# Two-layer trunk: gated delta mixer, retention, gated convolutional feed-forward blocks

A Trainium2 kernel in Tile, and a series of changes to it. Each change is traced through the code, then its result is given.

The kernel runs 1024 tokens of width 1024 through a gated delta layer and a retention layer, each followed by a gated feed-forward block, with modulated layer norms between them. The large matrix products split each float32 operand into a high and a low F32R part and issue three matmuls per tile into PSUM; `strassen` and `proj_gen` cut the large products into seven-product block schemes. `act` and `dve` split operands, evacuate PSUM and normalize rows, `pool` takes some elementwise work, and DMAs on `sp`, `act` and `pool` move weights and the DRAM scratch tensors. Every SBUF and PSUM tile belongs to a tag with a fixed number of slots, which `BUFS` gives for the `sb` pool. The framework's dependency tracking orders accesses to tiles, and manual dependencies pin parts of the PE order.

## The inputs

The reference program's inputs, by name, type and shape:

~~~text
x: float32 [1, 1024, 1024]
c: float32 [1, 1024]
cond_w: float32 [1024, 1024]
cond_b: float32 [1024]
ada_w: float32 [2, 1024, 6144]
ada_b: float32 [2, 6144]
ln_g: float32 [2, 2, 1024]
ln_b: float32 [2, 2, 1024]
ffn_up: float32 [2, 1024, 5632]
ffn_conv_w: float32 [2, 3, 2816]
ffn_conv_b: float32 [2, 2816]
ffn_down: float32 [2, 2816, 1024]
gdn_w_in: float32 [1024, 4112]
gdn_conv_w: float32 [4, 3072]
gdn_a_log: float32 [8]
gdn_dt_bias: float32 [8]
gdn_norm_w: float32 [128]
gdn_w_out: float32 [1024, 1024]
ret_w_in: float32 [1024, 6144]
ret_w_out: float32 [2048, 1024]
gmlp_w_in: float32 [1024, 4096]
gmlp_ln_g: float32 [2048]
gmlp_ln_b: float32 [2048]
gmlp_w_s: float32 [8, 128, 128]
gmlp_b_s: float32 [8, 128]
gmlp_w_out: float32 [2048, 1024]
sb_w_in: float32 [1024, 3072]
sb_w_out: float32 [1024, 1024]
~~~

## The kernel

This version passes the check below. Parts that the changes do not touch are left out, as marked.

~~~python
import math
from contextlib import ExitStack, nullcontext
import numpy as np
import concourse.bass as bass
from concourse import mybir
from concourse._compat import with_exitstack
F32 = mybir.dt.float32
F32R = mybir.dt.float32r
AF = mybir.ActivationFunctionType
ALU = mybir.AluOpType
AX = mybir.AxisListType
P = 128
D = 1024
S = 1024
KT = D // P
HALF = 512
NCH = S // P
GH = 8
RH = 4
F = 2816
NF = F // P
HP = 3000
ABLK = ("11", "12", "22", "S1", "S2", "S3", "S4")
ALPHA = 4.0 ** 0.25
BAL = {"r11": 0, "r12": 0, "r22": 0, "rS1": 0, "rS2": 0, "rS3": 0, "rS4": 0, "rw21": 0, "rwT1": 0, "rwT2": 0, "rwT3": 0, "rwT4": 0, "rn": 0, "rh": 1, "011": 0, "012": 0, "022": 0, "0S1": 0, "0S2": 0, "0S3": 0, "0S4": 0, "0w21": 0, "0wT1": 0, "0wT2": 0, "0wT3": 0, "0wT4": 0, "0n": 1, "0h": 0, "f11": 0, "f12": 0, "f22": 0, "fS1": 0, "fS2": 0, "fS3": 0, "fS4": 0, "fw21": 0, "fwT1": 0, "fwT2": 0, "fwT3": 0, "fwT4": 0, "fn": 1, "fh": 0, "gw": 0, "gh": 0, "gn": 3, "b1": 0, "b2": 0, "b3": 0, "b4": 0, "bT": 0, "ba": 0, "rw11": 0, "rw22": 0, "0w11": 0, "0w22": 0, "fw11": 0, "fw22": 0}
LN_EPS = 1e-5
@with_exitstack
def trunk_kernel(ctx: ExitStack, tc, A):
    nc = tc.nc
    pe, act, dve, pool, sp = nc.tensor, nc.scalar, nc.vector, nc.gpsimd, nc.sync
    cp = ctx.enter_context(tc.tile_pool(name="cp", bufs=1))
    sb = ctx.enter_context(tc.tile_pool(name="sb", bufs=1))
    ps = ctx.enter_context(tc.tile_pool(name="ps", bufs=4, space=bass.MemoryType.PSUM))
    dr = ctx.enter_context(tc.tile_pool(name="dr", bufs=1, space=bass.MemoryType.DRAM))
    BUFS = {"hTa": 8, "hTb": 8, "qkv": 24, "aux": 4, "auh": 8, "lane": 4, "cv": 4, "ada": 1,
            "wr": 2, "wh": 2, "wl": 2, "t2": 3, "sm": 14, "sm2": 6, "st": 8, "s8": 6, "S": 4, "qx": 3, "fs": 1, "xT": 2}
    def tl(tag, shape, dt=F32, name=None):
        return sb.tile(shape, dt, tag=tag, name=name or tag, bufs=BUFS[tag])
    def two(tag, dt=F32, name=None):
        if tag in ("qkv", "auh"):
            return tl(tag, [P, HALF], dt, name), tl(tag, [P, HALF], dt, name)
        t = tl(tag, [P, 2, HALF], dt, name)
        return t[:, 0], t[:, 1]
    def ct(name, shape, dt=F32):
        return cp.tile(shape, dt, tag=name, name=name)
    def acc_tile():
        return ps.tile([P, HALF], F32, tag="acc", name="acc", bufs=4)
    def mm_tile():
        return ps.tile([P, HALF], F32, tag="mm", name="mm", bufs=2)
    def sc_tile():
        return ps.tile([P, HALF], F32, tag="sc", name="sc", bufs=2)
    def acc4():
        return [acc_tile(), acc_tile(), acc_tile(), acc_tile()]
    def bc(ap, n):
        return ap.unsqueeze(2).to_broadcast([ap.shape[0], ap.shape[1], n])
    def bm(ap, n):
        return ap.unsqueeze(1).to_broadcast([ap.shape[0], n, ap.shape[1]])
    def v4(ap):
        return ap.rearrange("p (c f) -> p c f", f=P)
    def flat(ap):
        return ap.rearrange("p a b -> p (a b)")
    def hs(half):
        return slice(half * HALF, (half + 1) * HALF)
    xs = [dr.tile([S, D], F32, tag=f"xs{i}", name=f"xs{i}") for i in range(3)]
    oTd = [dr.tile([GH, P, S], F32, tag="oTd0", name="oTd0")]
    def split(dst_h, dst_l, src, eng=dve):
        act.activation(dst_h, src, AF.Copy)
        eng.tensor_tensor(dst_l, src, dst_h, ALU.subtract)
    anchor = {}
    def after(key):
        return tc.issue_after(anchor[key].ins) if key in anchor else nullcontext()
    def kn(ap):
        return ap.rearrange("p (k n) -> p k n", n=P)
    def load_w(src, tags=("wh", "wl"), raw="wr", eng=dve):
        wr = tl(raw, [P, D])
        anchor["w"] = sp.dma_start(wr, src)
        wh = tl(tags[0], [P, D], F32R, name="wh")
        wl = tl(tags[1], [P, D], F32R, name="wl")
        split(wh, wl, wr, eng)
        return kn(wh), kn(wl)
    def mm3(acc, w, k, hl, first, last, mm=pe.matmul):
        wh, wl = w
        mm(acc, wl[:, k], hl[0], start=first, stop=False)
        mm(acc, wh[:, k], hl[1], start=False, stop=False)
        mm(acc, wh[:, k], hl[0], start=False, stop=last)
    bg = []
    bg_ps = [None]
    bg_tag = ["xT"]
    def bg_step(tile=mm_tile):
        bg_ps[0] = tile
        if bg:
            bg.pop(0)()
    def gemm_feat(src, hT_, step=True):
        w = load_w(src)
        accs = [acc_tile() for _ in hT_]
# ... lines 96 to 115 left out
    def col_sum(a, tile=None):
# ... lines 117 to 119 left out
        return pt
    def by_cols(banks, w, v, k):
        for j, bank in enumerate(banks):
            pe.matmul(bank[:, 0:1], w[:, j * P:(j + 1) * P], v[:, k:k + 1], start=(k == 0), stop=(k == KT - 1))
# ... lines 124 to 139 left out
    def vcol(name):
        a, n = VC[name]
        return vc[:, a:a + n]
# ... lines 143 to 151 left out
    def bias_cols(i, j):
        return ada_b[:, i * 48 + j * 8:i * 48 + j * 8 + 8]
# ... lines 154 to 207 left out
    def fold(i, which, ln_idx):
        sh, sc = vecs[i, 3 * which], vecs[i, 1 + 3 * which]
        g = ln_gc[:, ln_idx * 8:ln_idx * 8 + 8]
        b = ln_bc[:, ln_idx * 8:ln_idx * 8 + 8]
        scale = ct(f"fs{i}{which}", [P, KT])
        shift = ct(f"fh{i}{which}", [P, KT])
        dve.tensor_mul(scale, sc, g)
        dve.tensor_mul(shift, sc, b)
        dve.tensor_add(shift, shift, sh)
        return scale, shift
    def build_one(tag, xts, scale, shift, f, eng=dve):
        pt = mm_tile()
        for t in range(4):
            pe.transpose(pt[:, t * P:(t + 1) * P], xts[t][:, f * P:(f + 1) * P], ident)
        tmp = tl("t2", [P, HALF])
        act.activation(tmp, pt, AF.Identity, bias=shift[:, f:f + 1], scale=scale[:, f:f + 1])
        ht = two(tag, F32R, "hT")
        split(ht[0], ht[1], tmp, eng)
        return ht
    def build_hT(tag, xts, scale, shift, fr=range(KT)):
        return [build_one(tag, xts, scale, shift, f) for f in fr]
    def load_row(src, half, t, key=None, tag="lane"):
        xt = tl(tag, [P, D], name="xt")
        r0 = half * HALF + t * P
        with after(key), after("w" if key is None else None):
            sp.dma_start(xt, src[r0:r0 + P, :])
        return xt
    def mma(acc, t, a, w, first, last, mm):
        sl = slice(t * P, (t + 1) * P)
        mm(acc, a[1][:, sl], w[0], start=first, stop=False)
        mm(acc, a[0][:, sl], w[1], start=False, stop=False)
        mm(acc, a[0][:, sl], w[0], start=False, stop=last)
    def add_row(st, col, xv, c):
        dve.scalar_tensor_tensor(xv, xv, ALPHA, c, ALU.mult, ALU.add, accum_out=st[:, col:col + 1])
    def row_stats(st, xt):
        dve.tensor_tensor(st[:, 2:3], st[:, 0:1], st[:, 1:2], ALU.add)
        dve.tensor_scalar(st[:, 2:3], st[:, 2:3], -1.0 / D, None, ALU.mult)
# ... lines 245 to 248 left out
        pool.tensor_tensor(st[:, 3:4], st[:, 4:5], mhalf[:, 0:1], ALU.pow)
    def row_bn(st, xt, mv):
        dve.bn_aggr(mv[:, 0:2], st)
        dve.tensor_scalar(mv[:, 2:3], mv[:, 1:2], LN_EPS, None, ALU.add)
        pool.tensor_tensor(mv[:, 3:4], mv[:, 2:3], mhalf[:, 0:1], ALU.pow)
    def normalize(xt, st, on_act):
        if on_act:
            dve.tensor_tensor(st[:, 2:3], st[:, 2:3], st[:, 3:4], ALU.mult)
            act.activation(xt, xt, AF.Identity, bias=st[:, 2:3], scale=st[:, 3:4])
        else:
            dve.tensor_scalar(xt, xt, st[:, 2:3], st[:, 3:4], ALU.add, ALU.mult)
    def proj_ln(half, nk, get_hl, wsrc, xsrc, G, key=None, final=None, hooks=(), per=2, tag="lane", done=None):
        hooks = list(hooks)
        xts = []
# ... lines 263 to 267 left out
        stats = [tl("st", [P, 2, 6]) for _ in range(4)]
        def mmt(acc, t, hl, w, kk, first, last):
            sl = slice(t * P, (t + 1) * P)
            wh, wl = w
# ... lines 272 to 315 left out
    def ln_store(half, t, xts, dst, key):
        r0 = half * HALF + t * P
        anchor[key] = act.dma_start(dst[r0:r0 + P, :], xts[t])
    def gain_rows(n, key, tag="auh"):
        return [row_load(A[nm][n:n + 1, :], key, sp, tag) for nm in ("ln_g", "ln_b")]
    xg = [dr.tile([S, D], F32, tag=f"xg{i}", name=f"xg{i}") for i in range(3)]
    def ln_hooks(half, xts, tag, vecs2, out, dst, key, npool=0):
        def build(f):
            out.append(build_one(tag, xts, *vecs2(), f, pool if f < npool else dve))
        return ([lambda f=f: build(f) for f in range(KT)]
                + [lambda t=t: ln_store(half, t, xts, dst, key) for t in range(4)])
    def build_T(B, xts, scale, shift, tags):
        tags = dict(zip(("T1", "T2", "T3", "T4", "22"), tags))
        tags["12"] = tags["T1"]
        for nm in tags:
            B[nm] = [None] * 4
        def put(nm, k, src, eng=dve):
            t = two(tags[nm], F32R, nm)
            split(t[0], t[1], src, eng)
            B[nm][k] = t
        def load(f, tag):
            pt = mm_tile()
            for t in range(4):
                pe.transpose(pt[:, t * P:(t + 1) * P], xts[t][:, f * P:(f + 1) * P], ident)
            tmp = tl(tag, [P, HALF], name="bt")
            act.activation(tmp, pt, AF.Identity, bias=shift[:, f:f + 1], scale=scale[:, f:f + 1])
            return tmp
        def joined(hl):
            pt = mm_tile()
            for n, t in enumerate(hl):
                pe.matmul(pt, ident_r, t, start=n == 0, stop=n == 1)
            return pt
        raw = []
        for k, tg in enumerate((("qkv", "qkv"), ("qkv", "qkv"), ("t2", "t2"), ("t2", "ada"))):
            b12, b22 = load(k, tg[0]), load(4 + k, tg[1])
            put("12", k, b12)
            put("22", k, b22)
            raw.append((b12, b22))
        def rest():
            for k in range(4):
                t1, b22 = raw[k]
                x11 = joined(B["11"][k])
                dve.tensor_sub(b22, b22, t1)
                put("T3", k, b22)
                dve.tensor_add(b22, b22, x11)
                put("T2", k, b22)
                dve.tensor_sub(t1, t1, x11)
                put("T1", k, t1)
                dve.tensor_sub(b22, joined(B["21"][k]), b22)
                put("T4", k, b22)
        return rest
    xin = A["x"]
    gdn_cw = vcol("gdn_conv")
    norm_w = vcol("norm_w")
    def conv_half(tile_idx, acc, half, o, prev):
        raw = tl("cv", [P, 516], name="raw")
        if half == 0:
            pool.memset(raw[:, 0:3], 0.0)
        else:
            pool.tensor_copy(raw[:, 0:3], prev[:, HALF:HALF + 3])
        act.activation(raw[:, 3:515], acc, AF.Copy)
        w = gdn_cw[:, tile_idx * 4:tile_idx * 4 + 4]
        oh = o[half]
        act.activation(oh, acc, AF.Copy, scale=w[:, 3:4])
        for j in range(1, 4):
            dve.scalar_tensor_tensor(oh, raw[:, 3 - j:515 - j], w[:, 3 - j:4 - j], oh, ALU.mult, ALU.add)
# ... lines 382 to 409 left out
    def load_first(n):
        ti = first[n]
        src = A["gdn_wab"] if ti is None else A["gdn_wqkv"][ti]
        ws.append(load_w(src, ("wh", "wl") if n < 2 else ("aux", "aux"), "hTa"))
    def mod_loads(g):
        w = mw[g] = [tl("hTb" if g < 2 else "qkv", [P, HALF] if g > 1 else [P, 2, HALF], name="mvw") for _ in range(4 if g < 2 else 8)]
        for j, t in enumerate(w):
            sp.dma_start(t, A["ada0"][g][:, 2 * j:2 * j + 2] if g < 2 else A["ada0"][g][:, j])
    def mod_cols(g):
        w = mw[g]
        n = 2 * P if g == 0 else HALF
        a = tl("t2", [P, HALF], name="mva")[:, 0:n]
        bank = [sc_tile(), sc_tile()] if g == 0 else None
        for k in range(KT):
            wk = w[k // 2][:, k % 2] if g < 2 else w[k]
            if k == 0:
                dve.tensor_scalar(a, wk[:, 0:n], e[:, 0:1], None, ALU.mult)
            else:
                dve.scalar_tensor_tensor(a, wk[:, 0:n], e[:, k:k + 1], a, ALU.mult, ALU.add)
            if g == 0:
                by_cols(bank, wk[:, n:], e, k)
        pt = mm_tile()
        for j in range(n // P):
            pe.matmul(pt[:, j:j + 1], a[:, j * P:(j + 1) * P], ones[:, 0:1], start=True, stop=True)
        c = slice(2 * g, 2 * g + 2)
        dve.scalar_tensor_tensor(sc1[:, c], pt[:, 0:2], 1.0, bias_cols(0, 1)[:, c], ALU.add, ALU.add)
        if g == 0:
            for j in range(2):
                dve.tensor_add(sh1[:, j:j + 1], bank[j][:, 0:1], bias_cols(0, 0)[:, j:j + 1])
        else:
            dve.tensor_add(sh1[:, c], pt[:, 2:4], bias_cols(0, 0)[:, c])
    xT = {}
    def turn(half, f):
# ... lines 443 to 445 left out
        return pt
    def hold(half, fs):
        for f in fs:
            if half == 0 and f > 3:
                if f % 2 == 0:
                    xT["w"] = tl("wr", [P, 2, HALF], name="xT")
                t = xT["w"][:, f % 2]
            else:
                t = tl("auh" if half else "xT", [P, HALF], name="xT")
            act.activation(t, turn(half, f), AF.Copy)
            xT[half, f] = t
    def first_k(half, f):
        src = xT[half, f] if (half, f) in xT else turn(half, f)
        tmp = tl("t2", [P, HALF])
        act.activation(tmp, src, AF.Identity, bias=sh1[:, f:f + 1], scale=sc1[:, f:f + 1])
        ht = two(("hTa", "hTb")[half], F32R, "hT")
        split(ht[0], ht[1], tmp)
        hT[half].append(ht)
        if accs[half] is None:
            accs[half] = [sc_tile(), sc_tile()] if half else acc4()
        for n, acc in enumerate(accs[half]):
            mm3(acc, ws[n], f, ht, f == 0, f == KT - 1)
    xt = [[tl("lane", [P, 2, HALF], name="xt") for _ in range(4)], [[None, None] for _ in range(4)]]
    xt[0] = [(t[:, 0], t[:, 1]) for t in xt[0]]
    def load_x(half, c):
        for t in range(4):
            if half:
                xt[1][t][c] = tl("auh", [P, HALF], name="xt")
            r0 = half * HALF + t * P
            sp.dma_start(xt[half][t][c], xin[r0:r0 + P, hs(c)])
    mod_loads(0)
    load_x(0, 0)
    load_first(0)
    mod_cols(0)
    hold(0, range(2, 4))
    for n in range(1, 4):
        load_first(n)
    mod_loads(1)
    load_x(0, 1)
    first_k(0, 0)
    first_k(0, 1)
    mod_cols(1)
    hold(0, range(4, 8))
    mod_loads(2)
    load_x(1, 0)
    first_k(0, 2)
    first_k(0, 3)
    mod_cols(2)
    hold(1, range(4))
    mod_loads(3)
    load_x(1, 1)
    first_k(0, 4)
    first_k(0, 5)
    mod_cols(3)
    for f in range(4):
        first_k(1, f)
    first_k(0, 6)
    first_k(0, 7)
    for f in range(4, 8):
        first_k(1, f)
    abh = []
    prevs = {}
    def first_out(n, half, acc):
        ti = first[n]
        if ti is None:
            t = tl("cv", [P, 516], name="ab")
            act.activation(t[:, 0:HALF], acc, AF.Copy)
            abh.append(t)
            return
        if half == 0:
            feats[ti] = two("qkv", F32, "qkv")
        prevs[ti] = conv_half(ti, acc, half, feats[ti], prevs.get(ti))
    for half in range(2):
# ... lines 519 to 524 left out
    def c64(name, dt=F32):
        return ct(name, [P, NCH, GH], dt)
    U, DT, R, St = {}, {}, {}, {}
    cj, ir = {}, {}
    RTX = {}
# ... lines 530 to 532 left out
    def pq(inst, cost):
        if pin[0] is not None:
            tc.add_manual_dep(inst.ins, pin[0].name,
# ... lines 536 to 538 left out
        clk[0] += cost
    def pm(out, lhsT, rhs, start=True, stop=True, cost=0.216, **kw):
        pq(pe.matmul(out, lhsT, rhs, start=start, stop=stop, **kw), cost)
    def ptr(out, src):
        pq(pe.transpose(out, src, ident), 0.109)
    def after_ev(*names):
        return ("ev", names)
    def emit(name, lat=0.0):
        events[name] = clk[0] + lat
# ... lines 548 to 582 left out
    def fx(ti, n):
        return feats[ti][n // 4][:, n % 4 * P:(n % 4 + 1) * P]
    def q4s(q4):
        return slice(q4 * 4, (q4 + 1) * 4)
    free = {"qkv": BUFS["qkv"] - 2 * (len(first) - 1), "lane": 4, "aux": 4, "auh": 8, "t2": 3}
    def take(tag, n):
        while free[tag] < n:
            yield lambda: free[tag] >= n
        free[tag] -= n
    def give(tag, n):
        free[tag] += n
# ... lines 594 to 624 left out
    Ld = dr.tile([GH, P, S], F32, tag="Ld", name="Ld")
# ... lines 626 to 675 left out
    def t_solve(qd_):
# ... lines 677 to 679 left out
        X = tl("lane", [P, 32, 32], name="X")
# ... lines 681 to 686 left out
        Y = tl("lane", [P, 32, 32], name="Y")
        dve.transpose(flat(Y), flat(X))
        T = tl("lane", [P, 32, 32], name="T")
# ... lines 690 to 700 left out
        RX = tl("lane", [P, 32, 32], name="RX")
        dve.transpose(flat(RX), flat(T))
        TP = tl("lane", [P, 32, 32], name="TP")
        act.activation(TP, T.rearrange("p i j -> p j i"), AF.Copy)
        TX = tl("lane", [P, 32, 32], name="TX")
# ... lines 706 to 711 left out
    def rx(h, n):
        return R[h][n // 4][:, n % 4 * P:n % 4 * P + P]
    def dx_(h, n):
        return DT[h, n // 4][:, n % 4 * P:n % 4 * P + P]
    def t_chain(p):
        heads = pairs[p]
        yield after_ev(("T", p // 2), ("Dt", p - 1))
        RX, TX = RTX[p // 2]
# ... lines 720 to 842 left out
    def vrx(h, n):
        return fx(2 * GH + h, n)
# ... lines 845 to 923 left out
    zd = dr.tile([GH, P, S], F32, tag="zd", name="zd")
    def ssq_late(ti):
        yield LAT["ssq"]
        ssq_tile(ti, ptr)
        emit(("f", ti), 1.0)
# ... lines 929 to 976 left out
    LAT = {"kk": 3.05, "ld": 1.14, "g1": 17.30, "gm": 2.50, "mm": 1.81, "T": 4.98, "X": 3.38, "fs": 2.2, "T0": 5.00, "t1": 1.65, "t2": 2.35, "t3": 1.34, "D": 2.67, "s1": 1.60, "s2": 1.22, "s3": 1.26, "tail": 12.31, "ssq": 9.30, "fv": 2.85}
# ... lines 978 to 982 left out
    K, V = GH, 2 * GH
# ... lines 984 to 1014 left out
    def out_hl(raws):
        done = {}
        def get(half, k):
            hl = done.pop((half, k), None)
            if hl is None:
                hl = two("hTb", F32R, "hl")
                split(hl[0], hl[1], raws[k][half])
                if len(raws) == GH:
                    done[half, k] = hl
            return hl
        return get
# ... lines 1026 to 1030 left out
    def strassen(hT0, xts, scale, shift, items, tags=("hTb", "hTb", "qkv", "qkv", "aux"), direct=False, beside=None, spare="lane"):
        B = {"11": hT0[:4], "21": hT0[4:]}
        nblk = [0]
        nacc = [0]
        def mm_on(*a, **kw):
            return pe.matmul(*a, skip_group_check=True, **kw)
        def side(n, s):
            out = []
            for u in items[n][:2]:
                w = load_w(u)
                X = acc_tile()
                for i, b in enumerate((("11", "21"), ("12", "22"))[s]):
                    for k in range(4):
                        mm3(X, w, k + 4 * i, B[b][k], i == 0 and k == 0, i == 1 and k == 3)
                out.append(X)
            return out
        ahead, sinks = [], []
        for n in range(2):
            X = side(n, 0)
            if direct:
                sinks.append(items[n][2]())
                for i in range(2):
                    sinks[n](2 * i, X[i], None)
                continue
            ahead.append([tl("cv", [P, 516], name="ah")[:, 0:HALF] for _ in range(2)])
            for t, x in zip(ahead[n], X):
                act.activation(t, x, AF.Copy)
        rest = build_T(B, xts, scale, shift, tags)
        def block(src):
            n = nblk[0]
            nblk[0] += 1
            t = tl(("wh", "wl")[n % 2], [P, 2, HALF], F32R, name="wb")
            split(t[:, 0], t[:, 1], src)
            return kn(t[:, 0]), kn(t[:, 1])
        def prod(src, b, onto=None):
            w = block(src)
            if onto is None:
                nacc[0] += 1
                acc = (acc_tile, acc_tile, sc_tile)[nacc[0] % 3]()
            else:
                acc = onto
            for k in range(4):
                mm3(acc, w, k, B[b][k], onto is None and k == 0, k == 3, mm_on if onto is not None else pe.matmul)
            return acc
        def psub(x, y, op=ALU.subtract):
            t = mm_tile()
            dve.tensor_tensor(t, x, y, op)
            return t
        def wino(n, sink):
# ... lines 1080 to 1092 left out
            a11, a12, a21, a22 = raws
            def copy_of(X, tag="cv"):
                t = tl(tag, [P, 516] if tag == "cv" else [P, HALF], name="pc")[:, 0:HALF]
                act.activation(t, X, AF.Copy)
                return t
            X = prod(a11, "11")
# ... lines 1099 to 1102 left out
            Z = prod(s1, "T1")
            z5 = copy_of(Z)
            s4 = psub(a12, s2)
            prod(s2, "T2", X)
            u2 = copy_of(X)
            s3 = psub(a11, a21)
            prod(s4, "22", Z)
            sink(1, Z, u2)
            bg_step()
            prod(s3, "T3", X)
            u3 = copy_of(X, "t2")
            sink(3, X, z5)
            sink(2, prod(a22, "T4"), u3)
            bg_step()
        bg_tag[0] = spare
        for n in range(2):
            if not direct:
                sinks.append(items[n][2]())
                for i in range(2):
                    sinks[n](2 * i, ahead[n][i], None)
            X = side(n, 1)
            for i in range(2):
                sinks[n](2 * i + 1, X[i], None)
            if n == 0:
                rest()
            if items[n][3]:
                items[n][3]()
        for n in range(2, len(items)):
            wino(n, items[n][2]())
            if items[n][3]:
                items[n][3]()
        bg_tag[0] = "wr"
        return B
    def ablk_of(src, tag="cv"):
        def ablk(nm, j):
            raw = tl(tag, [P, 516 if tag == "cv" else HALF], name="ar")[:, 0:HALF]
            anchor["w"] = anchor["a"] = sp.dma_start(raw, src[j, ABLK.index(nm)])
            return raw
        return ablk
    def proj_gen(nj, ablk, wsrc, slots, xsrc, G, final, ln_next, tag, ltags, dst, key, mm=pe.matmul, gate=None, gain=None):
        bal = {nm: BAL[ltags[4] + nm] for nm in ABLK + ("w11", "w21", "w22", "wT1", "wT2", "wT3", "wT4", "n", "h")}
        pa = [tl("aux", [P, 2, HALF], name="pa") for _ in range(4)]
        p1 = [pa[t // 2][:, t % 2] for t in range(4)]
# ... lines 1146 to 1148 left out
        C, X, R = {}, {}, {}
# ... lines 1150 to 1157 left out
        def load_b(bn, j):
            if bn not in src:
                return
            if bn == "11":
                t = C[j] = keep("c", j)
            elif bn == "T1":
                t = X[j] = keep("x", j)
            else:
                t = R[bn, j] = tl("qkv", [P, HALF], name="Br")
            m = src[bn]
            anchor["w"] = sp.dma_start(t, wsrc[(m[1] == "2") * 1, j][:, hs((m[0] == "2") * 1)])
# ... lines 1169 to 1184 left out
        def ops(n):
            if n in ready:
                return ready.pop(n)
            p, j = n // nj, n % nj
            an, bn = prods[p][:2]
            early = not gate and p < (7 if final else 5)
            ra, rb = ablk(an, j), bblk(bn, j)
            last = an == "22"
            at = ltags[0] if last and j >= nj - ltags[3] else ("wl", "hTb", "wr")[n % 3] if early else ("wl", "wr")[n % 2]
            wt = (ltags[1] if last and j >= nj - ltags[2] else ("wh", "hTb", "hTb")[n % 3] if early
                  else ("wh", "auh")[n % 2] if gate and p > 1 else "wh")
            a = two(at, F32R, "ab")
            split(a[0], a[1], ra)
            w = two(wt, F32R, "bb")
            split(w[0], w[1], rb)
            if bn == "22":
                dve.tensor_tensor(X[j], rb, X[j], ALU.subtract)
            with after("a"):
                for st in steps[n + ahead:n + ahead + 1]:
                    load_b(*st)
            return a, w
        def ops_ahead(n):
            if n < len(steps) and not (gate and n <= 2 * nj):
                ready[n] = ops(n)
        xts = [[], []]
        stats = [[], []]
        grows = gain_rows(gain[0], key) if gain else None
        def gain_half(n):
            hf, rs = n // 4, slice(HALF + n % 4 * P, HALF + (n % 4 + 1) * P)
            x = tl("lane", [P, HALF], name="xg")
            with after("w"):
                sp.dma_start(x, gain[1][rs, hs(hf)])
            for r, op in zip(grows, (ALU.mult, ALU.add)):
                pool.tensor_tensor(x, x, r[hf], op)
            pool.dma_start(xsrc[rs, hs(hf)], x)
        def xload(half, t):
            xt = load_row(xsrc if half or not gain else gain[1], half, t)
            if half == 0 and gain:
                for r, op in zip(grows, (ALU.mult, ALU.add)):
                    for hf in range(2):
                        pool.tensor_tensor(xt[:, hs(hf)], xt[:, hs(hf)], r[hf], op)
            xts[half].append(xt)
            stats[half].append(flat(tl("st", [P, 2, 6])))
        def last_rows(t):
            xt, st = xts[1][t], stats[1][t]
            mv = tl("s8", [P, 4], name="mv")
            dve.bn_stats(st[:, 0:6], xt[:, hs(0)])
            row_bn(st.rearrange("p (a b) -> p a b", a=2), xt, mv)
            (gB, bB), out = final
            r0 = HALF + t * P
            for h2 in range(2):
                dve.scalar_tensor_tensor(xt[:, hs(h2)], xt[:, hs(h2)], mv[:, 0:1], gB[h2], ALU.subtract, ALU.mult)
            for h2 in range(2):
                dve.scalar_tensor_tensor(xt[:, hs(h2)], xt[:, hs(h2)], mv[:, 3:4], bB[h2], ALU.mult, ALU.add)
                sp.dma_start(out[r0:r0 + P, hs(h2)], xt[:, hs(h2)])
        def late(half, t):
            return final and half and t > 1
        def before_last(t):
            lo, hi = xts[1][t][:, hs(0)], xts[1][t][:, hs(1)]
# ... lines 1244 to 1261 left out
        def finish(half, t, nh, c):
            add_row(stats[half][t], nh, xts[half][t][:, hs(nh)], c)
# ... lines 1264 to 1268 left out
        def f1(t, acc):
            act.activation(p1[t], acc, AF.Copy)
# ... lines 1271 to 1274 left out
        def f5(t, acc):
            dve.tensor_tensor(z5[t], acc, p1[t], ALU.add)
        def f3(t, acc):
            z35.append(tl("cv", [P, 516], name="u2")[:, 0:HALF])
            dve.tensor_tensor(z35[t], acc, z5[t], ALU.add)
# ... lines 1280 to 1283 left out
        def f7(t, acc):
            dve.tensor_tensor(z5[t], acc, z5[t], ALU.add)
            gained(1, t, 1, z5[t])
# ... lines 1287 to 1305 left out
        for p, (an, bn, fin) in enumerate(prods):
            onto = p in (1, 5, 6)
            mm_ = (lambda *a, p=p, onto=onto, **kw: (mm if p < 2 else pe.matmul)(*a, skip_group_check=onto, **kw))
            if p in (2, 3):
                accs = [sc_tile(), sc_tile(), acc_tile(), acc_tile()] if p == 2 else [acc_tile(), acc_tile(), sc_tile(), sc_tile()]
            elif not onto:
                accs = acc4()
            tail = []
            depth = ltags[3] if p == 6 else 2
            for j in range(nj):
                if gate and p < 2:
                    yield gate(j)
                    yield from take("qkv", 2)
                    give("qkv", 2)
                a, w = ops(p * nj + j)
                ops_ahead(p * nj + j + 1)
                if gain and p < 2 and j % 2 == 0 and p * 4 + j // 2 < 8 and j < 8:
                    gain_half(p * 4 + j // 2)
                if gate and p == 2 and j < 4:
                    xload(0, j)
                if not gate and p == 2 and j % 2 == 0 and j < 8:
                    xload(0, j // 2)
                if p == 3 and j < 4:
                    finish(0, j, 0, c11[j])
                if j >= nj - depth:
                    tail.append((j, a, w))
                else:
                    for t in range(4):
                        mma(accs[t], t, a, w, j == 0 and not onto, False, mm_)
                        yield 0.0
                for _ in range(3 if p == 5 else 1):
                    if later:
                        later.pop(0)()
                if p == 5 and not later:
                    for _ in range(-(-16 // (nj - 4))):
                        if hooks:
                            hooks.pop(0)()
# ... lines 1343 to 1358 left out
            if p == 4:
                hooks = [] if final else ln_hooks(0, xts[0], tag, ln_next, outs, dst, key, bal["h"])
                hooks += [lambda t=t: xload(1, t) for t in range(4)]
        if not final:
            for t in range(4):
                ln_store(1, t, xts[1], dst, key)
        return outs, xts[1]
    def proj_st(g):
        while True:
            try:
                next(g)
            except StopIteration as e:
                return e.value
    def layer_tail(i, mix, wout, xsrc, x_mid, x_out, ln_next, final):
        sc2, sh2 = fold(i, 1, 2 * i)
        if i == 0:
            hT0 = []
            get = out_hl(mix)
            G1 = rows[0, 2]
            xts = proj_ln(0, GH, get, wout, xsrc, G1, ("x", i))
            hooks = ln_hooks(0, xts, "hTa", lambda: (sc2, sh2), hT0, x_mid, ("mid", i), BAL["gh"])
            xts = proj_ln(1, GH, get, wout, xsrc, G1, ("x", i), hooks=hooks, tag="aux")
            hooks = ln_hooks(1, xts, "hTa", lambda: (sc2, sh2), [], x_mid, ("mid", i))
            for h in hooks[KT:]:
                h()
        else:
            mix.append((sc2, sh2))
            hT0, xts = proj_st(mix[0])
        bg_ada(i, 5, "row")
        if i == 0:
# ... lines 1389 to 1392 left out
        ad = dr.tile([NF // 2, 7, P, HALF], F32, tag=f"ad{i}", name=f"ad{i}")
        up = A["ffn_up"][i]
        spare = ("aux", "lane")[i]
        def pair_items(fp):
            g, o = [], []
            def gate_start():
                g.extend(tl(spare, [P, D], name="g") for _ in range(2))
                def gate(q, a, b):
                    dst = g[q // 2][:, hs(q % 2)]
                    if b is None:
                        act.activation(dst, a, AF.Copy)
                    else:
                        dve.tensor_tensor(dst, a, b, ALU.add)
                return gate
            def conv():
                for q in range(4):
                    f, hf = 2 * fp + q // 2, q % 2
                    gv = g[q // 2]
                    w = cw[:, 3 * f:3 * f + 3]
                    t = tl("qkv", [P, HALF], name="o")
                    act.activation(t, gv[:, hs(hf)], AF.Copy, scale=w[:, 2:3])
                    for j in (1, 2):
                        c0 = HALF if hf else j
                        c1 = HALF * (hf + 1)
                        tv = t[:, c0 - HALF * hf:]
                        dve.scalar_tensor_tensor(tv, gv[:, c0 - j:c1 - j], w[:, 2 - j:3 - j], tv, ALU.mult, ALU.add)
                    act.activation(t, t, AF.Silu, bias=cb[:, f:f + 1])
                    o.append(t)
            def store(nm, q):
                sp.dma_start(ad[fp, ABLK.index(nm)], o[q])
            def up_start():
                seen = []
                def gated(q, a, b):
                    c = a
                    if b is not None:
                        dve.tensor_tensor(c, a, b, ALU.add)
                    dve.tensor_tensor(o[q], o[q], c, ALU.mult)
                    if q != 1:
                        store({0: "11", 2: "12", 3: "22"}[q], q)
                    seen.append(q)
                    if len(seen) == 4:
                        for d, x, y, op, nm in ((1, 1, 3, ALU.add, "S1"), (0, 1, 0, ALU.subtract, "S2"),
                                                (2, 2, 0, ALU.subtract, "S4"), (3, 3, 0, ALU.subtract, "S3")):
                            pool.tensor_tensor(o[d], o[x], o[y], op)
                            store(nm, d)
                return gated
            return [(up[4 * fp], up[4 * fp + 2], gate_start, conv), (up[4 * fp + 1], up[4 * fp + 3], up_start, None)]
        strassen(hT0, xts, sc2, sh2, [it for fp in range(NF // 2) for it in pair_items(fp)], ("hTb", "hTb", "qkv", "qkv", ("lane", "aux")[i]), spare=spare)
        slots = {"c": "hTa", "x": "qkv"}
        gb2 = gain_rows(3, ("mid", i), "hTb") if final else None
        return proj_st(proj_gen(NF // 2, ablk_of(ad, "qkv"), A["ffn_down"][i], slots, xg[i + 1], rows[i, 5],
                       (gb2, x_out) if final else None, ln_next, "hTb", ("hTb", "hTa", 8, 6, "f") if final else ("qkv", "hTa", 8, 4, "0"), x_out, ("out", i), gain=(2 * i, x_mid)))
    g1 = two("auh", F32, "g1")
    for nh in range(2):
        pt = mm_tile()
        for c in range(4):
            dg = tl("S", [P, P], name="dg")
            dve.tensor_scalar(dg, ident, vecs[0, 2][:, nh * 4 + c:nh * 4 + c + 1], None, ALU.mult)
            pe.matmul(pt[:, c * P:(c + 1) * P], ones, dg, start=True, stop=True)
        act.activation(g1[nh], pt, AF.Copy)
    rows[0, 2] = g1
    raws = gate_phase(A["gdn_wz"], 0, GH, ["qkv"] * GH, zearly, kept)
    fbox = {}
    def next0():
# ... lines 1457 to 1477 left out
    qd = dr.tile([2, RH, 2, P, S], F32, tag="qd", name="qd")
    gd = dr.tile([16, P, S], F32, tag="gd", name="gd")
    od = dr.tile([8, 7, P, HALF], F32, tag="od", name="od")
    def rope_item(h, j):
        def start():
            c = {}
            def sink(q, a, b):
                c[q] = c_of(q, a, b)
                hf = q % 2
                if hf not in c or hf + 2 not in c:
                    return
                x1, x2 = c[hf], c[hf + 2]
                cos, sin = trig()
                m = tl("lane", [P, 2, HALF], name="rm")
                dve.tensor_mul(m[:, 0], x2, sin[hf])
                dve.tensor_mul(x2, x2, cos[hf])
                dve.tensor_mul(m[:, 1], x1, sin[hf])
                dve.tensor_mul(x1, x1, cos[hf])
                dve.tensor_add(m[:, 1], m[:, 1], x2)
                dve.tensor_sub(m[:, 0], x1, m[:, 0])
                pool.dma_start(qd[j, h].rearrange("d p s -> p d s")[:, :, hs(hf)], m)
            return sink
        u = 8 * j + 2 * h
        return A["ret_wqk"][u], A["ret_wqk"][u + 1], start, None
    def gate_item(u):
        def start():
            def sink(q, a, b):
                c = c_of(q, a, b) if b is not None else tl("cv", [P, 516], name="sg")[:, 0:HALF]
                act.activation(c, a if b is None else c, AF.Silu)
                act.dma_start(gd[u + q // 2][:, hs(q % 2)], c)
            return sink
        return A["ret_wg"][u], A["ret_wg"][u + 1], start, None
    sc_r, sh_r = next0()
    gb = []
    def scale_rows(n):
        for u in range(2 * (n - 4), 2 * (n - 4) + 2) if 4 <= n < 12 else ():
            c, rs = u // 8, slice(u % 8 * P, u % 8 * P + P)
            if u % 8 == 0:
                gb[:] = [tl("auh", [P, HALF], name="gb") for _ in range(2)]
                for t, nm in zip(gb, ("ln_g", "ln_b")):
                    sp.dma_start(t, A[nm][1:2, hs(c)].to_broadcast([P, HALF]))
            x = tl("auh", [P, HALF], name="xg")
            with after("i"):
                sp.dma_start(x, xs[1][rs, hs(c)])
            pool.tensor_tensor(x, x, gb[0], ALU.mult)
            pool.tensor_tensor(x, x, gb[1], ALU.add)
            pool.dma_start(xg[0][rs, hs(c)], x)
    ropes = [rope_item(h, j) for h in range(RH) for j in range(2)]
    units = [gate_item(u) for u in range(0, 16, 2)]
    order = units[:2]
    for n in range(6):
        order += ropes[n + (n + 1) // 3:n + 1 + (n + 2) // 3] + [units[2 + n]]
    B = strassen(h0, xts, sc_r, sh_r, order, ("hTa", "aux", "qkv", "qkv", "hTa"), True, scale_rows)
    hT = [h0, []]
    xlo = []
    for t in range(4):
        if t % 2 == 0:
            xw = tl("lane", [P, 2, HALF], name="xlo")
        x = xw[:, t % 2]
        r0 = HALF + t * P
        with after(("out", 0)):
            sp.dma_start(x, xs[1][r0:r0 + P, 0:HALF])
        xlo.append(x)
    hT[1] = build_hT("hTa", xlo, sc_r, sh_r, range(4)) + B["22"]
    def ret_v(h, half):
        accs = acc4()
# ... lines 1544 to 1585 left out
    def core(h):
# ... lines 1587 to 1594 left out
        for n in range(NCH):
# ... lines 1596 to 1620 left out
            if n > 0:
                for j in range(2):
                    pm(po, r["qx"][:, j], St[:, j], start=False, stop=(j == 1), cost=0.857)
            give("qkv", 2)
            yield [(-0.1, ret_back(h, n, po))]
            yield RL["c"]
            St, r = Sn, rn
        emit(("core", h))
    def ret_back(h, n, po):
        st = tl("st", [P, 2, 6], name="rst")
        dve.bn_stats(st[:, 0], po)
        mv = tl("s8", [P, 4], name="mv")
        dve.bn_aggr(mv[:, 0:2], st[:, 0])
        dve.tensor_scalar(mv[:, 2:3], mv[:, 1:2], 1e-6, None, ALU.add)
        pool.tensor_tensor(mv[:, 3:4], mv[:, 2:3], mhalf[:, 0:1], ALU.pow)
        on = tl("t2", [P, HALF], name="on")
        dve.tensor_scalar(on, po, mv[:, 0:1], mv[:, 3:4], ALU.subtract, ALU.mult)
        yield RL["b"]
        sl = slice(n * P, (n + 1) * P)
        g = tl("cv", [P, 516], name="gt")[:, 0:HALF]
        sp.dma_start(v4(g), gd[4 * h:4 * h + 4, :, sl].rearrange("j p t -> p j t"))
        pt = mm_tile()
        for j in range(4):
            ptr(pt[:, j * P:(j + 1) * P], on[:, j * P:(j + 1) * P])
        ot = tl("cv", [P, 516], name="ot")[:, 0:HALF]
        dve.tensor_mul(ot, pt, g)
        s4 = slice(n % 4 * P, (n % 4 + 1) * P)
        def pair_view(t):
            return t.rearrange("p (j a f) -> p a j f", a=2, f=P)
        def blk(nm):
            return od[2 * h:2 * h + 2, ABLK.index(nm), :, s4].rearrange("j p t -> p j t")
        ov = pair_view(ot)
        if n < 4:
            for a, nm in enumerate(("11", "12")):
                anchor["x", 1] = act.dma_start(blk(nm), ov[:, a])
            if n == 3:
                emit(("ob", h), RL["o"])
            return
        pv = pair_view(tl("cv", [P, 516], name="op")[:, 0:HALF])
        for a, nm in enumerate(("11", "12")):
            sp.dma_start(pv[:, a], blk(nm))
        act.dma_start(blk("22"), ov[:, 1])
        for d, x, y, op, nm in ((ov[:, 0], ov[:, 0], ov[:, 1], ALU.add, "S1"), (pv[:, 0], ov[:, 0], pv[:, 0], ALU.subtract, "S2"),
                                (pv[:, 1], pv[:, 1], pv[:, 0], ALU.subtract, "S4"), (ov[:, 1], ov[:, 1], pv[:, 0], ALU.subtract, "S3")):
            pool.tensor_tensor(d, x, y, op)
            sp.dma_start(blk(nm), d)
    def load_qk(h, j):
        out = []
        for hf in range(2):
            t = two(("aux", "auh")[j], F32, "qk")
            for d in range(2):
                sp.dma_start(t[d], qd[j, h, d][:, hs(hf)])
            out.append(t)
        return out
    RL = {"v": 2.57, "q": 5.9, "f": 3.35, "p": 0.55, "c": 2.75, "b": 3.21, "o": 4.42}
# ... lines 1676 to 1696 left out
_PARTS = [("cond_b", 8), ("ada_b", 96), ("ln_g", 32), ("ln_b", 32), ("gdn_conv", 96), ("norm_w", 1),
          ("ffn_conv0", 3 * NF), ("ffn_conv1", 3 * NF), ("ffn_convb0", NF), ("ffn_convb1", NF), ("zeta", RH)]
VC = {}
# ... lines 1700 to 1704 left out
def _units(w):
    k, n = w.shape
    return w.reshape(k // P, P, n // P, P).transpose(2, 1, 0, 3).reshape(n // P, P, (k // P) * P)
def _kunits(w):
    k, n = w.shape
    return w.reshape(k // 256, 2, P, n // HALF, HALF).transpose(3, 0, 2, 1, 4).reshape(n // HALF, k // 256, P, 1024)
def _cols(v):
    return v.reshape(-1, P).T
# ... lines 1713 to 1768 left out
def kernel(**inputs):
# ... lines 1770 to 1774 left out
    for name, a in _layout({k: np.asarray(v) for k, v in inputs.items()}).items():
        a = np.ascontiguousarray(a)
        arrays[f"in_{name}"] = a
        A[name] = nc.dram_tensor(f"in_{name}", a.shape, mybir.dt.from_np(a.dtype), kind="ExternalInput").ap()
    A["out"] = nc.dram_tensor("out_0_dram", (S, D), F32, kind="ExternalOutput").ap()
# ... lines 1780 to 1784 left out
~~~

## The check

Each version is built for the chip and then run in the instruction-level simulator with its race detector on. The run must end, and the outputs must be finite and agree with the reference within bounds. A version can fail by a data race (a PSUM bank conflict among them), a semaphore race, a deadlock, NaN or inf, wrong values, a read of memory that it has not written, or a refusal by the build. The simulator fills memory that was never written with NaN and refuses most reads of bytes that still belong to an earlier tile. Tile gives a tile its slot at its first write; tiles of one tag take their slots in the order in which the code first writes them, while other ready work may be reordered; a deadlock over slots is found when the kernel is built.

## Change 1, to the kernel above

~~~diff
--- before.py
+++ after.py
@@ -324,7 +324,7 @@
             out.append(build_one(tag, xts, *vecs2(), f, pool if f < npool else dve))
         return ([lambda f=f: build(f) for f in range(KT)]
                 + [lambda t=t: ln_store(half, t, xts, dst, key) for t in range(4)])
-    def build_T(B, xts, scale, shift, tags):
+    def build_T(B, xts, scale, shift, tags, direct):
         tags = dict(zip(("T1", "T2", "T3", "T4", "22"), tags))
         tags["12"] = tags["T1"]
         for nm in tags:
@@ -351,6 +351,28 @@
             put("12", k, b12)
             put("22", k, b22)
             raw.append((b12, b22))
+        def states():
+            banks = [(mm_tile, sc_tile)[k % 2]() for k in range(4)]
+            first = [True] * 4
+            for nm, parts, sign in (("T1", (("11", 1), ("12", -1)), -1), ("T2", (("22", 1),), 1),
+                                    ("T3", (("11", -1),), 1), ("T4", (("11", 1), ("21", -1)), -1)):
+                for k in range(4):
+                    n = len(parts) * 2
+                    for i, (b, sg) in enumerate(parts):
+                        for j in range(2):
+                            pm(banks[k], ident_r if sg > 0 else m_lowr, B[b][k][j], start=first[k],
+                               stop=2 * i + j == n - 1, skip_group_check=True)
+                            first[k] = False
+                    t = two(tags[nm], F32R, nm)
+                    if sign > 0:
+                        split(t[0], t[1], banks[k])
+                    else:
+                        act.activation(t[0], banks[k], AF.Copy, scale=-1.0)
+                        dve.scalar_tensor_tensor(t[1], banks[k], -1.0, t[0], ALU.mult, ALU.subtract)
+                    B[nm][k] = t
+                yield
+        if not direct:
+            return states()
         def rest():
             for k in range(4):
                 t1, b22 = raw[k]
@@ -1034,14 +1056,16 @@
         nacc = [0]
         def mm_on(*a, **kw):
             return pe.matmul(*a, skip_group_check=True, **kw)
-        def side(n, s):
+        def side(n, s, mm=pe.matmul, before=None):
             out = []
             for u in items[n][:2]:
                 w = load_w(u)
+                if before:
+                    next(before, None)
                 X = acc_tile()
                 for i, b in enumerate((("11", "21"), ("12", "22"))[s]):
                     for k in range(4):
-                        mm3(X, w, k + 4 * i, B[b][k], i == 0 and k == 0, i == 1 and k == 3)
+                        mm3(X, w, k + 4 * i, B[b][k], i == 0 and k == 0, i == 1 and k == 3, mm)
                 out.append(X)
             return out
         ahead, sinks = [], []
@@ -1055,7 +1079,7 @@
             ahead.append([tl("cv", [P, 516], name="ah")[:, 0:HALF] for _ in range(2)])
             for t, x in zip(ahead[n], X):
                 act.activation(t, x, AF.Copy)
-        rest = build_T(B, xts, scale, shift, tags)
+        rest = build_T(B, xts, scale, shift, tags, direct)
         def block(src):
             n = nblk[0]
             nblk[0] += 1
@@ -1120,10 +1144,15 @@
                 sinks.append(items[n][2]())
                 for i in range(2):
                     sinks[n](2 * i, ahead[n][i], None)
-            X = side(n, 1)
+            if not direct:
+                if n == 0:
+                    pin[0] = None
+                X = side(n, 1, pm, rest)
+            else:
+                X = side(n, 1)
             for i in range(2):
                 sinks[n](2 * i + 1, X[i], None)
-            if n == 0:
+            if n == 0 and direct:
                 rest()
             if items[n][3]:
                 items[n][3]()
@@ -1215,14 +1244,14 @@
             with after("w"):
                 sp.dma_start(x, gain[1][rs, hs(hf)])
             for r, op in zip(grows, (ALU.mult, ALU.add)):
-                pool.tensor_tensor(x, x, r[hf], op)
-            pool.dma_start(xsrc[rs, hs(hf)], x)
+                dve.tensor_tensor(x, x, r[hf], op)
+            act.dma_start(xsrc[rs, hs(hf)], x)
         def xload(half, t):
             xt = load_row(xsrc if half or not gain else gain[1], half, t)
             if half == 0 and gain:
                 for r, op in zip(grows, (ALU.mult, ALU.add)):
                     for hf in range(2):
-                        pool.tensor_tensor(xt[:, hs(hf)], xt[:, hs(hf)], r[hf], op)
+                        dve.tensor_tensor(xt[:, hs(hf)], xt[:, hs(hf)], r[hf], op)
             xts[half].append(xt)
             stats[half].append(flat(tl("st", [P, 2, 6])))
         def last_rows(t):
@@ -1319,11 +1348,13 @@
                     give("qkv", 2)
                 a, w = ops(p * nj + j)
                 ops_ahead(p * nj + j + 1)
-                if gain and p < 2 and j % 2 == 0 and p * 4 + j // 2 < 8 and j < 8:
-                    gain_half(p * 4 + j // 2)
+                if gain and p == 0 and j < 8:
+                    gain_half(j)
+                if gain and p == 1 and j % 2 == 0 and j < 8:
+                    xload(0, j // 2)
                 if gate and p == 2 and j < 4:
                     xload(0, j)
-                if not gate and p == 2 and j % 2 == 0 and j < 8:
+                if not gate and not gain and p == 2 and j % 2 == 0 and j < 8:
                     xload(0, j // 2)
                 if p == 3 and j < 4:
                     finish(0, j, 0, c11[j])
@@ -1372,6 +1403,7 @@
     def layer_tail(i, mix, wout, xsrc, x_mid, x_out, ln_next, final):
         sc2, sh2 = fold(i, 1, 2 * i)
         if i == 0:
+            act.activation(m_lowr, ident, AF.Copy, scale=-1.0)
             hT0 = []
             get = out_hl(mix)
             G1 = rows[0, 2]
@@ -1519,9 +1551,9 @@
             x = tl("auh", [P, HALF], name="xg")
             with after("i"):
                 sp.dma_start(x, xs[1][rs, hs(c)])
-            pool.tensor_tensor(x, x, gb[0], ALU.mult)
-            pool.tensor_tensor(x, x, gb[1], ALU.add)
-            pool.dma_start(xg[0][rs, hs(c)], x)
+            dve.tensor_tensor(x, x, gb[0], ALU.mult)
+            dve.tensor_tensor(x, x, gb[1], ALU.add)
+            act.dma_start(xg[0][rs, hs(c)], x)
     ropes = [rope_item(h, j) for h in range(RH) for j in range(2)]
     units = [gate_item(u) for u in range(0, 16, 2)]
     order = units[:2]
~~~

For non-direct `strassen` calls it builds T1 to T4 by accumulating identity and `m_lowr` matmuls in PSUM between `side`'s products, and it moves gain work to `dve` and `act` with an earlier `xload`. Two things are to be checked: whether T2's `hTb` tiles get slots without waiting on work `pm` pins behind them, and whether nothing later needs the old contents of `m_lowr`.

The feed-forward calls pass `("hTb", "hTb", "qkv", "qkv", ...)`, and `tags["12"] = tags["T1"]`. So `hTb`, with 8 slots, receives four "12" tiles in `build_T` and four T1 tiles at the first `next(before, None)`. The second `next` asks for T2 with 0 slots free. T1 is read in `wino`, later. "12" is read by `side(0, 1)` and `side(1, 1)`, so its slots come free only through the matmuls of `side(1, 1)`.

Those matmuls go through `pm`, where `pq` ties each one behind `pin[0]`. The third `next` puts T3's matmuls into that chain ahead of them, and T3 accumulates into the same `banks[k]` that T2's `split` must read first. T2's `split` waits for a slot, the slot for `side(1, 1)`, `side(1, 1)` for T3's matmuls, and those for T2's `split`. The circle is closed.

`m_lowr` is rewritten at the start of `layer_tail` for `i == 0`; the printed code after that reads it only in `states`, as the negated identity. The slots of `hTb` stop the build.

Verdict: it deadlocks.

Result: the version deadlocked.

~~~text
DeadlockException: Deadlock detected!
Tile wr_13521 (needed by I-13523, InstDMACopy from kernel.py::1110) is waiting for a slot of tag 'xT' of pool 'sb' (bufs=2); all of that tag's slots are held by wr_13376, wr_13377.
Tile Bw_10725 (needed by I-10726, InstDMACopy from kernel.py::1197) is waiting for a slot of tag 'hTa' of pool 'sb' (bufs=8); all of that tag's slots are held by hT_6554, hT_6602, hT_6626, hT_6650, hT_6758, hT_6768, hT_6808, hT_6818.
Tile sinT_13339 (needed by I-13341, InstDMACopy from kernel.py::1508) is waiting for a slot of tag 'auh' of pool 'sb' (bufs=8); all of that tag's slots are held by cosT_13335, cosT_13336, rowb_10717, rowb_10718, rowb_10721, rowb_10722, rowb_7731, rowb_7732.
[cut]
~~~

## Change 2, to the kernel above

~~~diff
--- before.py
+++ after.py
@@ -1215,14 +1215,14 @@
             with after("w"):
                 sp.dma_start(x, gain[1][rs, hs(hf)])
             for r, op in zip(grows, (ALU.mult, ALU.add)):
-                pool.tensor_tensor(x, x, r[hf], op)
-            pool.dma_start(xsrc[rs, hs(hf)], x)
+                dve.tensor_tensor(x, x, r[hf], op)
+            act.dma_start(xsrc[rs, hs(hf)], x)
         def xload(half, t):
             xt = load_row(xsrc if half or not gain else gain[1], half, t)
             if half == 0 and gain:
                 for r, op in zip(grows, (ALU.mult, ALU.add)):
                     for hf in range(2):
-                        pool.tensor_tensor(xt[:, hs(hf)], xt[:, hs(hf)], r[hf], op)
+                        dve.tensor_tensor(xt[:, hs(hf)], xt[:, hs(hf)], r[hf], op)
             xts[half].append(xt)
             stats[half].append(flat(tl("st", [P, 2, 6])))
         def last_rows(t):
@@ -1319,11 +1319,13 @@
                     give("qkv", 2)
                 a, w = ops(p * nj + j)
                 ops_ahead(p * nj + j + 1)
-                if gain and p < 2 and j % 2 == 0 and p * 4 + j // 2 < 8 and j < 8:
-                    gain_half(p * 4 + j // 2)
+                if gain and p == 0 and j < 8:
+                    gain_half(j)
+                if gain and p == 1 and j % 2 == 0 and j < 8:
+                    xload(0, j // 2)
                 if gate and p == 2 and j < 4:
                     xload(0, j)
-                if not gate and p == 2 and j % 2 == 0 and j < 8:
+                if not gate and not gain and p == 2 and j % 2 == 0 and j < 8:
                     xload(0, j // 2)
                 if p == 3 and j < 4:
                     finish(0, j, 0, c11[j])
@@ -1519,9 +1521,9 @@
             x = tl("auh", [P, HALF], name="xg")
             with after("i"):
                 sp.dma_start(x, xs[1][rs, hs(c)])
-            pool.tensor_tensor(x, x, gb[0], ALU.mult)
-            pool.tensor_tensor(x, x, gb[1], ALU.add)
-            pool.dma_start(xg[0][rs, hs(c)], x)
+            dve.tensor_tensor(x, x, gb[0], ALU.mult)
+            dve.tensor_tensor(x, x, gb[1], ALU.add)
+            act.dma_start(xg[0][rs, hs(c)], x)
     ropes = [rope_item(h, j) for h in range(RH) for j in range(2)]
     units = [gate_item(u) for u in range(0, 16, 2)]
     order = units[:2]
~~~

It moves the `gain_half`, `xload` and `scale_rows` arithmetic from `pool` to `dve` and the stores to `act`, and packs `gain_half` into product 0 and `xload(0, ...)` into product 1. Two things are to be checked: whether the four `lane` tiles `xload` now takes earlier leave every other `lane` user a slot, and whether later reads of `xsrc` and `xg[0]` wait for the `act` stores.

`BUFS["lane"]` is 4. The printed calls with `gain` pass no `gate` and have `nj` = 11, so product 0 makes eight calls `gain_half(0)` to `gain_half(7)`. Each uses one `lane` tile for a load, two `dve` operations and a store, and nothing later touches that tile. Product 1 then makes four `xload(0, ...)` calls at j = 0, 2, 4, 6, which fill the tag. No `gain_half` is left in product 1, and the next printed `lane` request is `xload(1, t)`, appended to `hooks` at `p == 4` as before. The `lane` tiles of `strassen` have their last reads before `proj_gen` begins. Every `lane` request in `proj_gen` finds a slot that earlier work frees.

`xload(0, t)` reads `gain[1]`, not `xsrc`. `xload(1, t)` reads `xsrc` rows 512 and up, which the eight `act` stores wrote in product 0. `xsrc` here is `xg[i + 1]`; it and `xg[0]` are tracked `dr` tiles, so a later read waits for the store's full completion count, which the Trainium skill's DMA page equates with landed data. The issuing queue does not enter into it.

Verdict: it passes the check.

Result: the version passed the check.

## Change 3, on top of change 2

This one passes the check and is taken as given; a later change starts from it.

~~~diff
--- before.py
+++ after.py
@@ -487,16 +487,16 @@
     mod_cols(1)
     hold(0, range(4, 8))
     mod_loads(2)
+    mod_loads(3)
     load_x(1, 0)
     first_k(0, 2)
     first_k(0, 3)
     mod_cols(2)
-    hold(1, range(4))
-    mod_loads(3)
-    load_x(1, 1)
     first_k(0, 4)
     first_k(0, 5)
     mod_cols(3)
+    hold(1, range(4))
+    load_x(1, 1)
     for f in range(4):
         first_k(1, f)
     first_k(0, 6)
@@ -1034,14 +1034,16 @@
         nacc = [0]
         def mm_on(*a, **kw):
             return pe.matmul(*a, skip_group_check=True, **kw)
-        def side(n, s):
+        def side(n, s, mm=pe.matmul, before=None):
             out = []
             for u in items[n][:2]:
                 w = load_w(u)
+                if before:
+                    next(before, None)
                 X = acc_tile()
                 for i, b in enumerate((("11", "21"), ("12", "22"))[s]):
                     for k in range(4):
-                        mm3(X, w, k + 4 * i, B[b][k], i == 0 and k == 0, i == 1 and k == 3)
+                        mm3(X, w, k + 4 * i, B[b][k], i == 0 and k == 0, i == 1 and k == 3, mm)
                 out.append(X)
             return out
         ahead, sinks = [], []
@@ -1204,7 +1206,9 @@
                     load_b(*st)
             return a, w
         def ops_ahead(n):
-            if n < len(steps) and not (gate and n <= 2 * nj):
+            if gate and n < 2 * nj and ("ob", n % nj // 2) not in events:
+                return
+            if n < len(steps):
                 ready[n] = ops(n)
         xts = [[], []]
         stats = [[], []]
@@ -1637,6 +1641,15 @@
         pool.tensor_tensor(mv[:, 3:4], mv[:, 2:3], mhalf[:, 0:1], ALU.pow)
         on = tl("t2", [P, HALF], name="on")
         dve.tensor_scalar(on, po, mv[:, 0:1], mv[:, 3:4], ALU.subtract, ALU.mult)
+        s4 = slice(n % 4 * P, (n % 4 + 1) * P)
+        def blk(nm):
+            return od[2 * h:2 * h + 2, ABLK.index(nm), :, s4].rearrange("j p t -> p j t")
+        def pair_view(t):
+            return t.rearrange("p (j a f) -> p a j f", a=2, f=P)
+        if n > 3:
+            pv = pair_view(tl("cv", [P, 516], name="op")[:, 0:HALF])
+            for a, nm in enumerate(("11", "12")):
+                sp.dma_start(pv[:, a], blk(nm))
         yield RL["b"]
         sl = slice(n * P, (n + 1) * P)
         g = tl("cv", [P, 516], name="gt")[:, 0:HALF]
@@ -1646,11 +1659,6 @@
             ptr(pt[:, j * P:(j + 1) * P], on[:, j * P:(j + 1) * P])
         ot = tl("cv", [P, 516], name="ot")[:, 0:HALF]
         dve.tensor_mul(ot, pt, g)
-        s4 = slice(n % 4 * P, (n % 4 + 1) * P)
-        def pair_view(t):
-            return t.rearrange("p (j a f) -> p a j f", a=2, f=P)
-        def blk(nm):
-            return od[2 * h:2 * h + 2, ABLK.index(nm), :, s4].rearrange("j p t -> p j t")
         ov = pair_view(ot)
         if n < 4:
             for a, nm in enumerate(("11", "12")):
@@ -1658,13 +1666,10 @@
             if n == 3:
                 emit(("ob", h), RL["o"])
             return
-        pv = pair_view(tl("cv", [P, 516], name="op")[:, 0:HALF])
-        for a, nm in enumerate(("11", "12")):
-            sp.dma_start(pv[:, a], blk(nm))
         act.dma_start(blk("22"), ov[:, 1])
         for d, x, y, op, nm in ((ov[:, 0], ov[:, 0], ov[:, 1], ALU.add, "S1"), (pv[:, 0], ov[:, 0], pv[:, 0], ALU.subtract, "S2"),
                                 (pv[:, 1], pv[:, 1], pv[:, 0], ALU.subtract, "S4"), (ov[:, 1], ov[:, 1], pv[:, 0], ALU.subtract, "S3")):
-            pool.tensor_tensor(d, x, y, op)
+            dve.tensor_tensor(d, x, y, op)
             sp.dma_start(blk(nm), d)
     def load_qk(h, j):
         out = []
~~~

## Change 4, on top of change 2

~~~diff
--- before.py
+++ after.py
@@ -326,7 +326,7 @@
                 + [lambda t=t: ln_store(half, t, xts, dst, key) for t in range(4)])
     def build_T(B, xts, scale, shift, tags):
         tags = dict(zip(("T1", "T2", "T3", "T4", "22"), tags))
-        tags["12"] = tags["T1"]
+        tags["12"] = tags["T4"]
         for nm in tags:
             B[nm] = [None] * 4
         def put(nm, k, src, eng=dve):
@@ -352,15 +352,16 @@
             put("22", k, b22)
             raw.append((b12, b22))
         def rest():
-            for k in range(4):
-                t1, b22 = raw[k]
-                x11 = joined(B["11"][k])
+            for k, (t1, b22) in enumerate(raw):
+                dve.tensor_sub(t1, t1, joined(B["11"][k]))
+                put("T1", k, t1)
+            for k, (t1, b22) in enumerate(raw):
                 dve.tensor_sub(b22, b22, t1)
-                put("T3", k, b22)
-                dve.tensor_add(b22, b22, x11)
                 put("T2", k, b22)
-                dve.tensor_sub(t1, t1, x11)
-                put("T1", k, t1)
+            for k, (t1, b22) in enumerate(raw):
+                dve.tensor_sub(t1, b22, joined(B["11"][k]))
+                put("T3", k, t1)
+            for k, (t1, b22) in enumerate(raw):
                 dve.tensor_sub(b22, joined(B["21"][k]), b22)
                 put("T4", k, b22)
         return rest
@@ -1439,7 +1440,7 @@
                             store(nm, d)
                 return gated
             return [(up[4 * fp], up[4 * fp + 2], gate_start, conv), (up[4 * fp + 1], up[4 * fp + 3], up_start, None)]
-        strassen(hT0, xts, sc2, sh2, [it for fp in range(NF // 2) for it in pair_items(fp)], ("hTb", "hTb", "qkv", "qkv", ("lane", "aux")[i]), spare=spare)
+        strassen(hT0, xts, sc2, sh2, [it for fp in range(NF // 2) for it in pair_items(fp)], ("qkv", "hTb", "qkv", "hTb", ("lane", "aux")[i]), spare=spare)
         slots = {"c": "hTa", "x": "qkv"}
         gb2 = gain_rows(3, ("mid", i), "hTb") if final else None
         return proj_st(proj_gen(NF // 2, ablk_of(ad, "qkv"), A["ffn_down"][i], slots, xg[i + 1], rows[i, 5],
@@ -1529,7 +1530,7 @@
     order = units[:2]
     for n in range(6):
         order += ropes[n + (n + 1) // 3:n + 1 + (n + 2) // 3] + [units[2 + n]]
-    B = strassen(h0, xts, sc_r, sh_r, order, ("hTa", "aux", "qkv", "qkv", "hTa"), True, scale_rows)
+    B = strassen(h0, xts, sc_r, sh_r, order, ("qkv", "aux", "qkv", "hTa", "hTa"), True, scale_rows)
     hT = [h0, []]
     xlo = []
     for t in range(4):
~~~

It reorders `rest` to finish T1, T2, T3 and T4 one after another over all k, and changes the tags both `strassen` calls pass, with "12" sharing T4's tag. Two things are to be checked: whether each in-place update of `t1` and `b22` leaves the intended value for every later use, and whether the retagged tiles get slots while B["12"] and `raw` are still held.

In `raw[k]`, `t1` starts as block 12 and `b22` as block 22. The first loop leaves `t1` = 12 − 11, which is T1. The second leaves `b22` = 22 − 12 + 11, T2. The third sets `t1` = T2 − 11 = 22 − 12, T3, and the fourth `b22` = 21 − T2, T4. These are, up to rounding, the four values the old `rest` formed. Each `put` reads its value before a later loop overwrites it, and the tracked access makes the overwrite wait.

In the feed-forward calls `qkv` holds four `raw` tiles, eight for T1, eight for T3 and four `o` tiles: 24 of 24. `hTb` holds four "12" and four T2, so only T4 must wait, for "12", last read in `side(1, 1)`. That side reads "12" and "22" and needs `wr`, `wh`, `wl` and `acc` banks, never T4, so it runs and frees the slots.

In the direct call `hTa` holds four "12" and four "22", T4 waits for the same side, T2 takes the four `aux` slots, and `raw`, T1 and T3 take 20 of `qkv`. No circle forms.

Verdict: it passes the check.

Result: the version passed the check.

## Change 5, on top of change 3

~~~diff
--- before.py
+++ after.py
@@ -492,11 +492,11 @@
     first_k(0, 2)
     first_k(0, 3)
     mod_cols(2)
+    load_x(1, 1)
     first_k(0, 4)
     first_k(0, 5)
     mod_cols(3)
     hold(1, range(4))
-    load_x(1, 1)
     for f in range(4):
         first_k(1, f)
     first_k(0, 6)
@@ -1034,16 +1034,14 @@
         nacc = [0]
         def mm_on(*a, **kw):
             return pe.matmul(*a, skip_group_check=True, **kw)
-        def side(n, s, mm=pe.matmul, before=None):
+        def side(n, s):
             out = []
             for u in items[n][:2]:
                 w = load_w(u)
-                if before:
-                    next(before, None)
                 X = acc_tile()
                 for i, b in enumerate((("11", "21"), ("12", "22"))[s]):
                     for k in range(4):
-                        mm3(X, w, k + 4 * i, B[b][k], i == 0 and k == 0, i == 1 and k == 3, mm)
+                        mm3(X, w, k + 4 * i, B[b][k], i == 0 and k == 0, i == 1 and k == 3)
                 out.append(X)
             return out
         ahead, sinks = [], []
~~~

It moves `load_x(1, 1)` ahead of `first_k(0, 4)` and so ahead of `hold(1, range(4))`, and removes the `mm` and `before` parameters from `side`. Two things are to be checked: whether `hold(1, ...)` can obtain `auh` slots for its copies while both `load_x(1, ...)` sets occupy that tag, and whether every call of `side` relies only on `n` and `s`.

`load_x(1, 0)` and `load_x(1, 1)` write four `auh` tiles each, and both now precede `hold(1, range(4))`. `BUFS["auh"]` is 8, so the first copy in `hold` finds 8 of 8 held. The tiles of `load_x(1, 0)` carry columns 0 to 511, which are features 0 to 3, so they stay held until `turn(1, 3)` has read them. Those of `load_x(1, 1)` serve features 4 to 7, turned after that.

Each `turn` result is [128, 512] float32, one whole PSUM bank. The four `acc` banks belong to `accs[0]`, open until `first_k(0, 7)`, whose `t2` tile follows those of `first_k(1, 0)` to `first_k(1, 3)`. `mm` and `sc` have two banks each; the body of `turn` is left out, but every `pt` that the printed code makes comes from `mm_tile()`. So features 0 and 1 are turned, their copies wait for `auh`, feature 2 waits for a bank that those copies must free, and the `auh` slots wait for features 2 and 3. The circle is closed.

The printed calls `side(n, 0)` and `side(n, 1)` use only two arguments, and `mm` defaulted to `pe.matmul`, so that place changes nothing. The build ends in the slot deadlock.

Verdict: it deadlocks.

Result: the version deadlocked.

~~~text
DeadlockException: Deadlock detected!
Tile wr_931 (needed by I-932, InstDMACopy from kernel.py::76) is waiting for a slot of tag 'wr' (without tag= or offset=, a tile's tag is its name) of pool 'sb' (bufs=2); all of that tag's slots are held by wr_830, xT_350.
Tile wh_832 (needed by I-834, InstActivation from kernel.py::67) is waiting for a slot of tag 'wh' (without tag= or offset=, a tile's tag is its name) of pool 'sb' (bufs=2); all of that tag's slots are held by wh_192, wh_245.
Tile xT_511 (needed by I-517, InstActivation from kernel.py::455) is waiting for a slot of tag 'auh' of pool 'sb' (bufs=8); all of that tag's slots are held by xt_395, xt_397, xt_399, xt_401, xt_453, xt_455, xt_457, xt_459.
[cut]
~~~
